# A change to a kernel

A Trainium2 kernel in raw Bass. Each change is traced through the code before it is run; then its result is given, and at the end why.

## The inputs

From the reference program:

~~~python
D_MODEL = 1024
BATCH = 1
SEQ = 512
DEPTH = 2
CHUNK = 64
HEAD_DIM = 64
ROPE_THETA = 10000.0
RMS_EPS = 1e-6
A_Q_HEADS = 8
A_KV_HEADS = 2
A_WINDOW = 128
A_WINDOW_CHUNKS = A_WINDOW // CHUNK
B_HEADS = 4
B_LEFT_CHUNKS = 8
REL_CLIP = 128
C_HEADS = 4
C_BLOCK = 128
D_FF = 2816
CONV_WIDTH = 3
A_Q = A_Q_HEADS * HEAD_DIM
A_KV = A_KV_HEADS * HEAD_DIM
B_HD = B_HEADS * HEAD_DIM
C_HD = C_HEADS * HEAD_DIM
IN_SPLITS = [A_Q, A_KV, A_KV, B_HD, B_HD, B_HD, C_HD, C_HD, C_HD, C_HEADS]
N_IN = sum(IN_SPLITS)
N_BRANCH = 3
kernel_name = "hybrid_gated_swa_chunkrel_fox_convglu"
_drawn_inputs = setup_inputs
def setup_inputs(seed: int = 0) -> dict:
    key = jax.random.key(seed)
    ks = jax.random.split(key, 20)
    f32 = jnp.float32
    def nrm(k, shape, scale):
        return jax.random.normal(k, shape, f32) * scale
    L = DEPTH
    return {
        "x": nrm(ks[0], (BATCH, SEQ, D_MODEL), 1.0),
        "norm1_g": 1.0 + nrm(ks[1], (L, D_MODEL), 0.02),
        "w_in": nrm(ks[2], (L, D_MODEL, N_IN), D_MODEL ** -0.5),
        "b_f": 3.0 + nrm(ks[3], (L, C_HEADS), 0.5),
        "sinks": nrm(ks[4], (L, A_Q_HEADS), 0.5),
        "rel_bias": nrm(ks[5], (L, B_HEADS, 2 * REL_CLIP + 1), 0.1),
        "w_gate": nrm(ks[6], (L, D_MODEL, N_BRANCH * D_MODEL), D_MODEL ** -0.5),
        "b_gate": nrm(ks[7], (L, N_BRANCH * D_MODEL), 0.02),
        "w_br_a": nrm(ks[8], (L, A_Q, D_MODEL), A_Q ** -0.5),
        "w_br_b": nrm(ks[9], (L, B_HD, D_MODEL), B_HD ** -0.5),
        "w_br_c": nrm(ks[10], (L, C_HD, D_MODEL), C_HD ** -0.5),
        "w_out": nrm(ks[11], (L, D_MODEL, D_MODEL), D_MODEL ** -0.5),
        "norm2_g": 1.0 + nrm(ks[12], (L, D_MODEL), 0.02),
        "w_up": nrm(ks[13], (L, D_MODEL, 2 * D_FF), D_MODEL ** -0.5),
        "conv_w": nrm(ks[14], (L, CONV_WIDTH, 2 * D_FF), CONV_WIDTH ** -0.5),
        "conv_b": nrm(ks[15], (L, 2 * D_FF), 0.02),
        "w_down": nrm(ks[16], (L, D_FF, D_MODEL), D_FF ** -0.5),
        "final_g": 1.0 + nrm(ks[17], (D_MODEL,), 0.02),
    }
def setup_inputs(seed=0):
    import zlib
    import numpy as np
    out = dict(_drawn_inputs(seed))
    spreads = {}
    factors = {'norm1_g': 5.404,
     'sinks': 8.0,
     'rel_bias': 6.722,
     'b_gate': 8.0,
     'norm2_g': 2.786,
     'final_g': 2.873}
    for name, (base, spread) in spreads.items():
        noise = np.random.default_rng([zlib.crc32(name.encode()), seed]).standard_normal(out[name].shape)
        drawn = base * np.exp(spread * noise) if base else spread * noise
        out[name] = __import__('jax').numpy.asarray(drawn.astype(out[name].dtype))
    for name, factor in factors.items():
        out[name] = (out[name] * factor).astype(out[name].dtype)
    return out
~~~

## The kernel

This version passes the check below. Parts that the changes do not touch are left out, as marked.

~~~python
from contextlib import ExitStack
import concourse.bass as bass
import numpy as np
from concourse import mybir
F32 = mybir.dt.float32
F32R = mybir.dt.float32r
ACT = mybir.ActivationFunctionType
ALU = mybir.AluOpType
P = 128
L = 2
S = 512
D = 1024
C = D // P
T = S // P
HD = 64
Q_SCALE = HD ** -0.5
EPS = 1e-6
A_PAIRS, B_PAIRS, C_PAIRS = 4, 2, 2
PAIRS = A_PAIRS + B_PAIRS + C_PAIRS
REL_CLIP = 128
# ... lines 21 to 28 stand in the diff
RAW = 4
SPL = 2
SLOT = 8 * P
# ... lines 32 to 35 left out
MIX = WIN + GATES + WOUT
NMIX = len(MIX)
NUP = 2 * FF
NDOWN = 2 * 2 * C
UNITS = NMIX + NUP + NDOWN
PROJ_K = (A_PAIRS, B_PAIRS, C_PAIRS)
PROJ_K0 = (0, A_PAIRS, A_PAIRS + B_PAIRS)
Q_WIN = {0: 0, 1: 1, 2: 2, 3: 3, 6: 4, 7: 5, 12: 6, 13: 7}
# ... lines 44 to 60 left out
NPROB = TURN + 1
# ... lines 62 to 67 left out
def steps_per_unit():
    last_a = NA + PV
    done = [0 if u < 6 else min(last_a, round(last_a * (u - 6) / 13)) for u in range(20)]
    done += [last_a + min(NSTEP - NA, round((NSTEP - NA) * (u - 19) / 24)) for u in range(20, NMIX)]
    first = [0] + done[:-1]
# ... lines 73 to 89 left out
NBANK = 4
# ... lines 91 to 101 left out
        for part in range(2):
# ... lines 103 to 107 left out
    return np.concatenate([parts[n] for n in CONST_AT], 1).astype(np.float32)
# ... lines 109 to 137 left out
    def __init__(self, sem, per_layer, head=0):
        self.sem, self.per_layer, self.head = sem, per_layer, head
    def at(self, layer, n):
        return layer * self.per_layer + (n + 1 + self.head)
def build(nc, A):
    with ExitStack() as ctx:
        def sb(name, shape, dt=F32):
            return ctx.enter_context(nc.sbuf_tensor(name, shape, dt))
        def ps(name):
            return ctx.enter_context(nc.psum_tensor(name, [P, S], F32))
        def sem(name):
            return ctx.enter_context(nc.semaphore(name))
# ... lines 150 to 153 left out
        act2 = sb("act2", [P, HALVES[0], 2, S], F32R)
# ... lines 155 to 157 left out
        raw = sb("raw", [P, RAW, SLOT])
        whi = sb("whi", [P, SPL, SLOT], F32R)
        wlo = sb("wlo", [P, SPL, SLOT], F32R)
        rt = sb("rt", [P, S])
        tab = sb("tab", [P, 2, S])
        fq = sb("fq", [P, 4, S], F32R)
        fk = sb("fk", [P, S], F32R)
        rel = sb("rel", [P, 4, S])
        prob = [sb(f"prob{i}", [P, S]) for i in range(NPROB)]
        probT = sb("probT", [P, 2, TURNED])
        v_odd = sb("v_odd", [P, CHUNKS // 2 - 1, P])
        tmp = [sb(f"tmp{i}", [P, S]) for i in range(2)]
        consts = sb("consts", [P, CONST_COLS])
        def const(name):
            at, n = CONST_AT[name]
            return consts[:, at:at + n]
# ... lines 174 to 180 stand in the diff
        gate_b = sb("gate_b", [P, 3 * C])
        wf = sb("wf", [P, C, 4])
        wf_g = sb("wf_g", [P, C, 4])
        blank = sb("blank", [P, 2 * P], F32R)
        stat = sb("stat", [P, 2, T])
        mx = sb("mx", [P, 8])
        nmx = sb("nmx", [P, 8])
        sums = sb("sums", [P, 8])
        sink_e = sb("sink_e", [P, 8])
        rsum = sb("rsum", [P, 8])
# ... lines 191 to 203 stand in the diff
        acc = [q[:, m, :] for m in range(6)] + [k[:, 0, :], v[:, 0].rearrange("p t d -> p (t d)")]
        MERGED_AT = [0, 1, 2, 3, 4, 5, 8, 9]
        def pair(x):
            return x.rearrange("p (i n) -> p i n", i=2)
        ka_st = act2[:, PAIRS:PAIRS + 2]
# ... lines 209 to 222 left out
        bank = [ps(f"dense{i}") for i in range(NBANK)]
        bank_s = [ps("scores0"), ps("scores1")]
        bank_t = ps("turned")
        bank_y = ps("branch")
        bank_r = [bank_s[0], bank_s[1], bank_t, bank_y]
        raw_in = [sem(f"raw_in{i}") for i in range(RAW)]
# ... lines 229 to 243 left out
        w_lo = signal("w_lo", UNITS, RAW)
        used = signal("used", UNITS, SPL)
        group = signal("group", 12)
        h_mid = signal("h_mid", C)
        h_new = signal("h_new", 2 * C, C)
# ... lines 249 to 251 left out
        ssum_done = signal("ssum_done", 2 * C, C)
# ... lines 253 to 297 left out
        hp = signal("hp", 2 * FF)
# ... lines 299 to 303 left out
        silu = signal("silu", FF)
        glu = signal("glu", FF)
        glu_hi = signal("glu_hi", FF)
        glu_lo = signal("glu_lo", FF, 2)
        f_blank = sem("f_blank")
# ... lines 309 to 326 stand in the diff
        def wait_alone(eng, name, sem_, value):
            eng.wait_ge(sem_, value)
            eng.sem_inc(past_wait[name], 1)
        def gain(row, m):
            return gains[:, dsl(row * C + m, 1)]
# ... lines 332 to 340 left out
        for n_, u_ in enumerate(MIX):
            for kind_, c_, g_ in AHEAD[n_]:
                freed[g_] = (v_done, c_) if kind_ == "v" else freed[g_ - NBANK]
            for i_, g_ in enumerate(INSIDE[n_]):
# ... lines 345 to 351 left out
                else:
                    freed[g_] = (h_new, u_[1])
        block = ctx.enter_context(nc.Block())
# ... lines 355 to 367 stand in the diff
            def load_x(c):
                sp.dma_start(h[:, c, :], A["x"][:, c, :]).then_inc(x_in_s[c], 16)
            load_x(1)
            load_x(3)
            sp.dma_start(raw[:, 0, SLOT // 2:SLOT], A["w_in"][0, 0, :, SLOT // 2:SLOT]).then_inc(raw_in[0], 16)
# ... lines 373 to 383 left out
            def load_second():
                for i in range(2):
                    cols = slice(i * (SLOT // 2), (i + 1) * (SLOT // 2))
# ... lines 387 to 391 left out
            def load_next_first(l):
                sp.wait_ge(w_lo.sem, w_lo.at(l, UNITS - RAW))
                sp.dma_start(raw[:, 0, :], A["w_in"][l + 1, 0]).then_inc(raw_in[0], 16)
            def load_up(l, f, s, chunk):
                back = RAW if not isinstance(f, int) or f >= 2 else 2
                wait_alone(sp, "sp", w_lo.sem, w_lo.at(l, NMIX + f - back))
                sp.dma_start(raw[:, s, :], A["w_up"][l, dsl(chunk, 1)].rearrange("u p n -> p (u n)")).then_inc(raw_in[s], 16)
            def load_up_pair(l, half, j, jj):
                f = UP0[half] + 2 * j
                for i in range(2):
# ... lines 402 to 408 stand in the diff
                    sp.dma_start(raw[:, s, 0:cols], A[f"w_down{half}"][l, 2 * m + part]).then_inc(raw_in[s], 16)
            def load_layer_head(l):
                sp.wait_ge(scores.sem, scores.at(l, -1))
                sp.dma_start(tab[:, :, :], A["rotary"]).then_inc(tab_in, 16)
                sp.wait_ge(wf_s.sem, wf_s.at(l, -1))
                sp.dma_start(wf[:, :, :], A["w_f"][l]).then_inc(wf_in, 16)
                sp.wait_ge(gate_t.sem, gate_t.at(l, -1))
                sp.dma_start(small[:, :], A["small"][l]).then_inc(small_in, 16)
            def place_forget(l):
                sp.wait_ge(f_lo.sem, f_lo.at(l, 0))
                sp.wait_ge(f_blank, 1)
                for i in range(2):
                    for f in range(4):
                        row = F_ROW[f] + i
                        sp.dma_start(fq[row:row + 1, f, :].bitcast(F32), f_part[i][f:f + 1, :].bitcast(F32)).then_inc(f_rows, 16)
                    for s in range(2):
                        row = F_ROW[s] + 2 + i
                        sp.dma_start(fk[row:row + 33:32, :].bitcast(F32), f_part[i][s:s + 3:2, :].bitcast(F32)).then_inc(f_rows, 16)
# ... lines 427 to 441 stand in the diff
                        load_second()
                    elif n > 0:
                        load_mixer(l, n)
                    if l == 0 and n == 2:
                        sp.dma_start(consts[:, :], A["consts"]).then_inc(const_in, 16)
# ... lines 447 to 452 left out
                for half in range(2):
                    for j in range(2):
                        load_up_pair(l, half, j, j)
# ... lines 456 to 473 stand in the diff
            pe.sem_inc(used.sem, used.head)
            pe.sem_inc(turned.sem, turned.head)
# ... lines 476 to 478 left out
            def split_mm(out, col, s, xhi, xlo, start, stop, m=P):
                a, b = whi[:, s, col:col + m], wlo[:, s, col:col + m]
                mm(out, a, xhi, start=start, stop=False)
                mm(out, a, xlo, start=False, stop=False)
                return mm(out, b, xhi, start=False, stop=stop)
# ... lines 484 to 616 left out
            def mixer_unit(l, n):
                u, s = MIX[n], n % SPL
                tiles = mixer_tiles(u)
# ... lines 620 to 626 left out
                done = 0
# ... lines 628 to 663 left out
            def up_pair(l, half, j, jj, first):
                f = UP0[half] + 2 * j
                for i in range(2):
                    pe.wait_ge(w_lo.sem, w_lo.at(l, NMIX + f + i))
                    lead = first and half == 0
                    if not isinstance(j, int) or j >= 2:
                        before = (hp, 2 * (PAIR0[half] + j) + i - NBANK)
                    else:
                        before = (h_mid if half else h_new, C - NBANK + 2 * j + i)
# ... lines 673 to 679 stand in the diff
                        pe.wait_ge(hp.sem, hp.at(l, 2 * (PAIR0[half] + HALVES[half]) - NBANK + m))
                    elif part == 0:
                        done = (h_mid.sem, h_mid.at(l, m - NBANK)) if half == 0 else (h_new.sem, h_new.at(l, C + m - NBANK))
                        pe.wait_ge(*done)
                    for c in range(nk):
                        ch = part * nk + c
                        if m == 0:
                            pe.wait_ge(glu_lo.sem, glu_lo.at(l, PAIR0[half] + ch))
# ... lines 688 to 759 stand in the diff
            for l in range(L):
                for n in range(NMIX):
# ... lines 762 to 765 left out
                for half in range(2):
                    for j in range(2):
                        up_pair(l, half, j, j, j == 0)
# ... lines 769 to 778 stand in the diff
            act.sem_inc(p_t.sem, p_t.head)
            act.sem_inc(gate_t.sem, gate_t.head)
            def split_hi(l, n, s, r, arrived, cols):
                act.wait_ge(raw_in[r], arrived)
                act.wait_ge(used.sem, used.at(l, n - SPL))
                fn(whi[:, s, 0:cols], raw[:, r, 0:cols], ACT.Copy).then_inc(w_hi.sem, 1)
            def split_hi_mixer(l, n):
                split_hi(l, n, n % SPL, raw_slot(n), raw_value(l, n), unit_cols(MIX[n]))
            def split_hi_ffn(l, f, r, cols):
                split_hi(l, NMIX + f, r % SPL, r, raw_value_ffn(l, f, r), cols)
# ... lines 789 to 791 left out
            def square(m, ready, free_sq):
                act.wait_ge(h_new.sem, ready)
                if free_sq is not None:
                    act.wait_ge(ssum_done.sem, free_sq)
                fn(sq[m % 2][:, :], h[:, m, :], ACT.Square).then_inc(sq_done.sem, 1)
# ... lines 797 to 816 left out
            def first_square(c):
                if c >= 2:
                    act.wait_ge(ssum_done.sem, c - 1)
                to = ssum if c == 0 else sq[c % 2]
# ... lines 821 to 842 left out
            def split_qk_hi(l, item):
                kind, c, s, to = item
# ... lines 845 to 857 left out
            def step_exp_a(l, i):
# ... lines 859 to 862 left out
                for s in range(2):
                    last = fn(prob[i % NPROB][:, s * P:s * P + w], bank_s[i % 2][:, s * P:s * P + w], ACT.Exp,
                              bias=nmx[:, r + s:r + s + 1], accum_out=sums[:, r + s:r + s + 1])
                act.wait_ge(s_sink.sem, s_sink.at(l, i))
                fn(sink_e[:, r:r + 2], sink_e[:, r:r + 2], ACT.Exp).then_inc(s_exp.sem, 1)
            def step_exp(l, i):
# ... lines 869 to 873 left out
                fn(prob[i % NPROB][:, 0:w], prob[i % NPROB][:, 0:w], ACT.Exp, bias=nmx[:, r:r + 1],
                   accum_out=sums[:, r:r + 1]).then_inc(s_exp.sem, 1)
# ... lines 876 to 901 left out
            def rotate(l, n):
# ... lines 903 to 906 left out
                scale = Q_SCALE if n in Q_WIN else 1.0
# ... lines 908 to 931 left out
            def conv_tap2(l, i, jj, pair):
                act.wait_ge(hp.sem, hp.at(l, 2 * pair + i))
                act.wait_ge(glu_lo.sem, glu_lo.at(l, pair - 2))
                fn(cv[i][jj], hpad[i][jj][:, 2:HP], ACT.Identity, scale=cpar(l, i * FF + pair, 2),
                   bias=cpar(l, i * FF + pair, 3)).then_inc(tap2.sem, 1)
            def up_pair(l, half, j, jj, before):
# ... lines 938 to 943 left out
                if before:
                    gated(l, half, j - 1, 1 - jj)
            def gated(l, half, j, jj):
                pair = PAIR0[half] + j
                conv_tap2(l, 1, jj, pair)
                act.wait_ge(tap0.sem, tap0.at(l, 2 * pair))
# ... lines 950 to 978 stand in the diff
                        split_hi_ffn(l, 0, 0, SLOT)
                    elif (l, n) == (0, 0):
                        act.wait_ge(second_in, 16)
                        fn(whi[:, 1, 0:SLOT // 2], raw[:, 1, 0:SLOT // 2], ACT.Copy).then_inc(second_hi, 1)
                        act.wait_ge(raw_in[1], 16)
                        fn(whi[:, 1, SLOT // 2:SLOT], raw[:, 1, SLOT // 2:SLOT], ACT.Copy).then_inc(w_hi.sem, 1)
# ... lines 985 to 1016 left out
                for half in range(2):
# ... lines 1018 to 1022 left out
                        root(l, 1)
                    up_pair(l, half, 1, 1, True)
# ... lines 1025 to 1079 stand in the diff
            dve.sem_inc(w_lo.sem, w_lo.head)
            dve.sem_inc(s_max.sem, s_max.head)
# ... lines 1082 to 1085 left out
            dve.sem_inc(glu_lo.sem, glu_lo.head)
# ... lines 1087 to 1105 left out
            def split_lo_mixer(l, n):
                split_lo(l, n, n % SPL, raw_slot(n), unit_cols(MIX[n]))
            def split_lo_ffn(l, f, r, cols):
                split_lo(l, NMIX + f, r % SPL, r, cols)
# ... lines 1110 to 1144 left out
            def split_qk_lo(l, n, item):
                kind, c, s, to = item
# ... lines 1147 to 1257 left out
            def after(l, n):
# ... lines 1259 to 1264 left out
                if u[0] == "win":
                    i = u[1]
                    if i in ROPE:
                        scale = Q_SCALE if i in Q_WIN else 1.0
# ... lines 1269 to 1317 left out
            def hp_evac(l, half, i, j, jj):
                dve.wait_ge(used.sem, used.at(l, NMIX + UP0[half] + 2 * j + i))
                ve.tensor_tensor(hpad[i][jj][:, 2:HP], bank[2 * jj + i][:, :], rt[:, :], ALU.mult).then_inc(hp.sem, 1)
            def taps(l, half, i, j, jj):
                pair = PAIR0[half] + j
                e = 2 * pair + i
                dve.wait_ge(tap2.sem, tap2.at(l, e))
                ve.scalar_tensor_tensor(out=cv[i][jj], in0=hpad[i][jj][:, 1:HP - 1], scalar=cpar(l, i * FF + pair, 1),
                                        in1=cv[i][jj], op0=ALU.mult, op1=ALU.add).then_inc(tap1.sem, 1)
                dve.wait_ge(tap1.sem, tap1.at(l, e))
                ve.scalar_tensor_tensor(out=cv[i][jj], in0=hpad[i][jj][:, 0:S], scalar=cpar(l, i * FF + pair, 0),
                                        in1=cv[i][jj], op0=ALU.mult, op1=ALU.add).then_inc(tap0.sem, 1)
            def gated(l, half, j, jj):
                pair = PAIR0[half] + j
                taps(l, half, 1, j, jj)
                dve.wait_ge(tanh.sem, tanh.at(l, pair))
                ve.scalar_tensor_tensor(out=th[jj], in0=th[jj], scalar=1.0, in1=cv[0][jj],
                                        op0=ALU.add, op1=ALU.mult).then_inc(silu.sem, 1)
                dve.wait_ge(silu.sem, silu.at(l, pair))
                dve.wait_ge(tap0.sem, tap0.at(l, 2 * pair + 1))
                ve.scalar_tensor_tensor(out=th[jj], in0=th[jj], scalar=0.5, in1=cv[1][jj],
                                        op0=ALU.mult, op1=ALU.mult).then_inc(glu.sem, 1)
            def gated_lo(l, half, j, jj):
                pair = PAIR0[half] + j
                dve.wait_ge(glu_hi.sem, glu_hi.at(l, pair))
# ... lines 1343 to 1349 stand in the diff
                                 ALU.add).then_inc(h_new.sem if half else h_mid.sem, 1)
            def up_pair(l, half, j, jj, before, before2):
# ... lines 1352 to 1366 left out
                if before:
                    gated(l, half, j - 1, 1 - jj)
                if before or half == 1:
                    hp_evac(l, half, 0, j, jj)
# ... lines 1371 to 1399 stand in the diff
            for l in range(L):
                for n in range(NMIX):
                    if n + 1 == NMIX:
                        split_lo_ffn(l, 0, 0, SLOT)
                    elif (l, n) == (0, 0):
                        dve.wait_ge(second_hi, 1)
                        ve.tensor_tensor(wlo[:, 1, 0:SLOT // 2], raw[:, 1, 0:SLOT // 2],
                                         whi[:, 1, 0:SLOT // 2].bitcast(F32), ALU.subtract).then_inc(second_lo, 1)
# ... lines 1408 to 1458 left out
                for half in range(2):
                    last = HALVES[half] - 1
                    up_pair(l, half, 0, 0, False, False)
                    up_pair(l, half, 1, 1, True, False)
# ... lines 1463 to 1473 stand in the diff
                            gated_lo(l, half, last - 1, 0)
                            taps(l, half, 0, last, 1)
                            hp_evac(l, half, 1, last, 1)
                        if u == 1:
                            gated(l, half, last, 1)
                        if u == 2:
                            gated_lo(l, half, last, 1)
# ... lines 1481 to 1512 stand in the diff
                if m == 0:
                    wait_alone(pool, "pool", sq_done.sem, ready)
                    nc.gpsimd.tensor_copy(ssum[:, :], sq[0][:, :]).then_inc(ssum_done.sem, 1)
                else:
                    pool.wait_ge(sq_done.sem, ready)
                    pool.wait_ge(ssum_done.sem, own)
                    nc.gpsimd.tensor_tensor(ssum[:, :], ssum[:, :], sq[m % 2][:, :], ALU.add).then_inc(ssum_done.sem, 1)
            zeros = k[:, 4, 0:2 * P]
            nc.gpsimd.memset(zeros, 0.0).then_inc(wf_zero, 1)
            pool.wait_ge(wf_zero, 1)
# ... lines 1523 to 1536 stand in the diff
    a = {name: np.ascontiguousarray(x) for name, x in inputs.items()}
    def chunks(x):
        x = x.reshape(*x.shape[:-1], -1, P)
        return np.moveaxis(x, -1, 0)
    norms = np.stack([a["norm1_g"], a["norm2_g"]], 1).reshape(2 * L, D)
# ... lines 1542 to 1550 left out
    def tiles(w, cols):
        w = w.reshape(L, w.shape[1] // P, P, w.shape[2] // cols, cols)
        return w.transpose(0, 3, 2, 1, 4).reshape(L, w.shape[3], P, -1)
    heads = [h * HD + i for p in range(A_PAIRS) for h in (p, p + A_PAIRS) for i in range(HD)]
    w_in = np.concatenate([a["w_in"][:, :, heads], a["w_in"][:, :, len(heads):18 * P]], 2)
    w_f = a["w_in"][:, :, 18 * P:18 * P + 4].reshape(L, C, P, 4).swapaxes(1, 2)
# ... lines 1557 to 1572 stand in the diff
    }
    nc = bacc.Bacc("TRN2", target_bir_lowering=False, num_devices=1, dynamic_dma_scratch_size=1024)
    aps = {}
# ... lines 1576 to 1582 stand in the diff
~~~

## The check

Each version is built for the chip and then run in the instruction-level simulator with its race detector on. The run must end, and the outputs must be finite and agree with the reference within bounds. A version can fail by a data race, a semaphore race, a deadlock, NaN or inf, wrong values, a read of memory that it has not written, or a refusal by the build. The simulator fills memory that was never written with NaN and refuses most reads of bytes that still belong to an earlier tile.

## Change 1, to the kernel above

~~~diff
--- before.py
+++ after.py
@@ -21,8 +21,6 @@
 D_FF = 2816
 FF = D_FF // P
 HALVES = (12, 10)
-LAST_GROUPS = HALVES[1] // 2
-LAST_UNITS = 2 * LAST_GROUPS
 NEG = -1e30
 LOWEST = -3e38
 WARM = 19
@@ -174,7 +172,7 @@
         ident, mean = const("ident"), const("mean")
         mask_b, mask_c = const("mask_b"), const("mask_c")
         frow, own_half, eps = const("frow"), const("own_half"), const("eps")
-        first = sb("first", [P, SLOT // 2 + 2 * L * C])
+        first = sb("first", [P, SLOT // 2 + (2 * L + 1) * C])
         gains = first[:, SLOT // 2:]
         conv = sb("conv", [P, L * 2 * FF * 4])
         small = sb("small", [P, 3 * C + 9])
@@ -191,13 +189,10 @@
         nsink = sb("nsink", [P, 4])
         hi_f = hg[:, 0].bitcast(F32)
         x_in = q[:, :, :].rearrange("p c s -> p (c s)").rearrange("p (t d) -> p t d", t=T)
-        out_st = x_in
+        y_out = q
         sq = [probT[:, i, 0:S] for i in range(2)]
         ssum = prob[2]
         f_lin, f_aux, f_min, f_cum = prob[0], prob[1], prob[2], probT[:, 0, 0:S]
-        y_sum = [[prob[t][:, :] for t in range(T)], [rel[:, t, :] for t in range(T)]]
-        y_gained = [out_st[:, t, 0:S] for t in range(T)]
-        gain_row, junk = tab[:, :, :].rearrange("p i s -> p (i s)"), tmp[0][:, :]
         rot, vt = tmp, tmp[1]
         q_st = [act2[:, p] for p in range(PAIRS)]
         f_part = [act2[0:4, PAIRS - 1, i, :] for i in range(2)]
@@ -309,18 +304,17 @@
         f_rows = sem("f_rows")
         wf_zero = sem("wf_zero")
         fin_mm = sem("fin_mm")
-        fin_tr = sem("fin_tr")
-        fin_res = sem("fin_res")
-        fin_sum = sem("fin_sum")
+        fin_h = sem("fin_h")
         fin_sq = sem("fin_sq")
-        fin_left = sem("fin_left")
-        fin_bias = sem("fin_bias")
-        fin_yg = sem("fin_yg")
+        fin_add = sem("fin_add")
+        fin_ms = sem("fin_ms")
         fin_root = sem("fin_root")
         fin_rec = sem("fin_rec")
-        gain_row_in = sem("gain_row_in")
+        fin_rt = sem("fin_rt")
+        fin_copy = sem("fin_copy")
+        fin_g = sem("fin_g")
         o_fin_v = sem("o_fin_v")
-        o_fin_a = sem("o_fin_a")
+        o_fin_p = sem("o_fin_p")
         stored = sem("stored")
         dsl = bass.ds
         past_wait = {e: sem(f"past_wait_{e}") for e in ("sp", "dve", "pool")}
@@ -355,13 +349,15 @@
         UP0 = (0, 2 * HALVES[0] + 2 * C)
         DOWN0 = (2 * HALVES[0], 2 * FF + 2 * C)
         PAIR0 = (0, HALVES[0])
-        def down_order(half):
+        def down_order(half, last=False):
             u = 0
-            for m4 in range(0, C, 4):
+            for block_of in (range(0, 4), range(4, C - 1), range(C - 1, C)) if last else (range(0, 4), range(4, C)):
                 for part in range(2):
-                    for m in range(m4, m4 + 4):
+                    for m in block_of:
                         yield u, m, part
                         u += 1
+        NDOWN_LAST = 2 * (C - 1)
+        SIDES = [slice(0, 2 * P), slice(2 * P, S)]
         @block.sync
         def _(sp):
             sp.dma_start(first[:, :], A["first"]).then_inc(half_in, 16)
@@ -402,7 +398,7 @@
                     load_up(l, f + i, (2 * jj + i) % RAW, i * FF + PAIR0[half] + j)
             def load_down(l, half):
                 cols = HALVES[half] // 2 * P
-                for u, m, part in down_order(half):
+                for u, m, part in down_order(half, (l, half) == (L - 1, 1)):
                     f = DOWN0[half] + u
                     s = f % RAW
                     sp.wait_ge(w_lo.sem, w_lo.at(l, NMIX + f - RAW))
@@ -427,15 +423,6 @@
             def load_rel(l):
                 sp.wait_ge(s_neg.sem, s_neg.at(l, -1))
                 sp.dma_start(rel[:, :, :], A["rel"][l]).then_inc(relrow_in, 16)
-            def load_down_last(l):
-                for u in range(LAST_UNITS):
-                    f = DOWN0[1] + u
-                    s = f % RAW
-                    sp.wait_ge(w_lo.sem, w_lo.at(l, NMIX + f - RAW))
-                    sp.dma_start(raw[:, s, :], A["w_down_last"][u]).then_inc(raw_in[s], 16)
-                    if u == RAW:
-                        sp.wait_ge(used.sem, used.at(l, NMIX + DOWN0[1] - 1))
-                        sp.dma_start(gain_row, A["gain_row"]).then_inc(gain_row_in, 16)
             for l in range(L):
                 for n in range(NMIX):
                     if (l, n) == (0, 1):
@@ -456,18 +443,18 @@
                     with sp.Fori(1, HALVES[half] // 2) as it:
                         for jj in range(2):
                             load_up_pair(l, half, it * 2 + jj, jj)
-                    if (l, half) == (L - 1, 1):
-                        load_down_last(l)
-                    else:
-                        load_down(l, half)
+                    load_down(l, half)
                 if l + 1 < L:
                     load_next_first(l)
-            for t in range(T):
-                for half in range(1 if t == T - 1 else 0, 2):
-                    sp.wait_ge(o_fin_v if half else o_fin_a, t + 1)
-                    sp.dma_start(A["out"][0, t * P:(t + 1) * P, half * S:(half + 1) * S],
-                                 out_st[:, t, half * S:(half + 1) * S]).then_inc(stored, 16)
-            sp.wait_ge(stored, 2 * T * 16)
+            def store(signal_, count, m0, m1, side):
+                sp.wait_ge(signal_, count)
+                sp.dma_start(A["out"][m0:m1, :, SIDES[side]].rearrange("c p s -> p c s"),
+                             y_out[:, m0:m1, SIDES[side]]).then_inc(stored, 16)
+            store(o_fin_v, 1, 5, C, 0)
+            store(o_fin_p, 1, 0, 5, 0)
+            store(o_fin_v, 2, 0, 3, 1)
+            store(o_fin_v, 3, 3, 6, 1)
+            sp.wait_ge(stored, 5 * 16)
         @block.tensor
         def _(pe):
             mm = nc.tensor.matmul
@@ -673,7 +660,10 @@
                     up_unit(l, i, before, 2 * jj + i, first=lead and i == 0)
             def down(l, half):
                 nk = HALVES[half] // 2
-                for u, m, part in down_order(half):
+                last_half = (l, half) == (L - 1, 1)
+                for u, m, part in down_order(half, last_half):
+                    if last_half and m == C - 1:
+                        continue
                     f = DOWN0[half] + u
                     pe.wait_ge(w_lo.sem, w_lo.at(l, NMIX + f))
                     if part == 0 and m < NBANK:
@@ -688,72 +678,36 @@
                         last = split_mm(bank[m % 4][:, :], c * P, f % SPL, act2[:, ch, 0, :], act2[:, ch, 1, :],
                                         part == 0 and c == 0, part == 1 and c == nk - 1)
                     last.then_inc(used.sem, 1)
-            def turn_residual(t, dh):
-                if dh == 1:
-                    pe.wait_ge(fin_res, t + 1)
-                for c in range(4):
-                    last = nc.tensor.transpose(bank_r[t][:, c * P:(c + 1) * P],
-                                               h[:, 4 * dh + c, t * P:(t + 1) * P], ident[:, :])
-                last.then_inc(fin_tr, 1)
-            def down_last(l):
-                def tile(dh, g, t, last_g):
-                    s = (DOWN0[1] + dh * LAST_GROUPS + g) % SPL
-                    for c in range(2):
-                        ch = 2 * g + c
-                        if dh == 0 and t == 0:
-                            pe.wait_ge(glu_lo.sem, glu_lo.at(l, PAIR0[1] + ch))
-                        a, b = whi[:, s, c * S:(c + 1) * S], wlo[:, s, c * S:(c + 1) * S]
-                        a_hi, a_lo = act2[:, ch, 0, t * P:(t + 1) * P], act2[:, ch, 1, t * P:(t + 1) * P]
-                        mm(bank[t][:, :], a_hi, a, start=ch == 0, stop=False)
-                        mm(bank[t][:, :], a_hi, b, start=False, stop=False)
-                        last = mm(bank[t][:, :], a_lo, a, start=False, stop=last_g and c == 1)
-                    return last
-                def half_tile(dh, g, t, side):
-                    s = (DOWN0[1] + dh * LAST_GROUPS + g) % SPL
-                    to = bank_r[0][:, 0:2 * P] if side else bank[t][:, 0:2 * P]
-                    for c in range(2):
-                        ch, at = 2 * g + c, c * S + side * 2 * P
-                        a, b = whi[:, s, at:at + 2 * P], wlo[:, s, at:at + 2 * P]
-                        a_hi, a_lo = act2[:, ch, 0, t * P:(t + 1) * P], act2[:, ch, 1, t * P:(t + 1) * P]
-                        mm(to, a_hi, a, start=side == 1 and c == 0, stop=False)
-                        mm(to, a_hi, b, start=False, stop=False)
-                        last = mm(to, a_lo, a, start=False, stop=c == 1)
-                    return last
-                for u in range(LAST_GROUPS):
-                    pe.wait_ge(w_lo.sem, w_lo.at(l, NMIX + DOWN0[1] + u))
-                    for t in range(T):
-                        if u == 0:
-                            pe.wait_ge(hp.sem, hp.at(l, 2 * FF - NBANK + t))
-                        last = tile(0, u, t, u == LAST_GROUPS - 1)
-                        if u == LAST_GROUPS - 1 and t < T - 1:
-                            last.then_inc(fin_mm, 1)
-                    last.then_inc(used.sem, 1)
-                    if u == 1:
-                        pe.wait_ge(h_mid.sem, h_mid.at(l, C - 1))
-                        for t in range(T):
-                            turn_residual(t, 0)
-                for u in range(LAST_GROUPS - 2):
-                    pe.wait_ge(w_lo.sem, w_lo.at(l, NMIX + DOWN0[1] + LAST_GROUPS + u))
-                    for t in range(T):
-                        if u == 0:
-                            pe.wait_ge(fin_sum, t + 1)
-                        last = tile(1, u, t, False)
-                    last.then_inc(used.sem, 1)
-                    if u == 1:
-                        for t in range(T):
-                            turn_residual(t, 1)
-                pe.wait_ge(w_lo.sem, w_lo.at(l, NMIX + DOWN0[1] + 2 * LAST_GROUPS - 2))
-                for t in range(2):
-                    tile(1, LAST_GROUPS - 2, t, False)
-                pe.wait_ge(w_lo.sem, w_lo.at(l, NMIX + DOWN0[1] + 2 * LAST_GROUPS - 1))
-                for t in range(T):
-                    if t >= 2:
-                        tile(1, LAST_GROUPS - 2, t, False)
-                    if t < T - 1:
-                        tile(1, LAST_GROUPS - 1, t, True).then_inc(fin_mm, 1)
-                pe.wait_ge(fin_res, T + 1)
+            def token_means(side):
+                pe.wait_ge(fin_add, side + 1)
+                for t in (2 * side, 2 * side + 1):
+                    last = mm(bank_t[:, t:t + 1], ssum[:, t * P:(t + 1) * P], mean[:, 0:1], start=True, stop=True)
+                last.then_inc(fin_ms, 1)
+            def spread_factors(side):
+                pe.wait_ge(fin_rec, side + 1)
+                for t in (2 * side, 2 * side + 1):
+                    last = nc.tensor.transpose(bank_y[:, t * P:(t + 1) * P], stat[:, 1, t:t + 1].to_broadcast([P, P]),
+                                               ident[:, :])
+                last.then_inc(fin_rt, 1)
+            def down_last_chunk(l):
+                nk = HALVES[1] // 2
+                pe.wait_ge(h_new.sem, h_new.at(l, C + C - 1 - NBANK))
                 for side in range(2):
-                    half_tile(1, LAST_GROUPS - 1, T - 1, side).then_inc(fin_mm, 1)
+                    to = bank_r[0][:, 0:2 * P] if side else bank[(C - 1) % NBANK][:, 0:2 * P]
+                    for part in range(2):
+                        f = DOWN0[1] + NDOWN_LAST + part
+                        if side == 0:
+                            pe.wait_ge(w_lo.sem, w_lo.at(l, NMIX + f))
+                        for c in range(nk):
+                            ch = part * nk + c
+                            last = split_mm(to, c * P, f % SPL, act2[:, ch, 0, SIDES[side]], act2[:, ch, 1, SIDES[side]],
+                                            part == 0 and c == 0, part == 1 and c == nk - 1)
+                            if (side, part, c) == (1, 1, 1):
+                                token_means(0)
+                    last.then_inc(fin_mm, 1)
+                spread_factors(0)
+                token_means(1)
+                spread_factors(1)
             pe.wait_ge(wf_zero, 2)
             for _ in range(WARM):
                 mm(bank_t[0:32, 0:2 * P], blank[:, 0:32], blank[:, :], start=True, stop=True)
@@ -769,10 +723,9 @@
                     with pe.Fori(1, HALVES[half] // 2) as it:
                         for jj in range(2):
                             up_pair(l, half, it * 2 + jj, jj, False)
+                    down(l, half)
                     if (l, half) == (L - 1, 1):
-                        down_last(l)
-                    else:
-                        down(l, half)
+                        down_last_chunk(l)
         @block.scalar
         def _(act):
             fn = nc.scalar.activation
@@ -950,29 +903,10 @@
                 fn(th[jj], cv[0][jj], ACT.Tanh, scale=0.5).then_inc(tanh.sem, 1)
                 act.wait_ge(glu.sem, glu.at(l, pair))
                 fn(act2[:, dsl(j, 1), 0, :].rearrange("p c s -> p (c s)"), th[jj], ACT.Copy).then_inc(glu_hi.sem, 1)
-            def down_last(l, last):
-                for u in range(LAST_UNITS):
-                    f = DOWN0[1] + u
-                    split_hi_ffn(l, f, f % RAW, SLOT)
-                    if u == 0:
-                        conv_tap2(l, 0, 1, PAIR0[1] + last)
-                    if u == 1:
-                        gated(l, 1, last, 1)
-                    if u == 2:
-                        fn(stat[:, 1, 0:1], eps, ACT.Sqrt)
-                    if u in (3, LAST_GROUPS + 2):
-                        dh = u // LAST_GROUPS
-                        if dh == 0:
-                            act.wait_ge(used.sem, used.at(l, NMIX + DOWN0[1] - 1))
-                        for t in range(T):
-                            act.wait_ge(fin_tr, dh * T + t + 1)
-                            fn(y_sum[dh][t], bank_r[t][:, :], ACT.Copy).then_inc(fin_res, 1)
-                    if u == LAST_GROUPS + 1:
-                        for t in range(T):
-                            act.wait_ge(fin_sum, t + 1)
-                            if t > 0:
-                                act.wait_ge(fin_sq, t)
-                            fn(junk, y_sum[0][t], ACT.Square, accum_out=mx[:, t:t + 1]).then_inc(fin_sq, 1)
+            def final_chunk(l, m):
+                act.wait_ge(h_new.sem, h_new.at(l, C + m))
+                fn(y_out[:, m, :], h[:, m, :], ACT.Copy, scale=gain(2 * L, m)).then_inc(fin_g, 1)
+                square(m, h_new.at(l, C + m), ssum_done.at(l, C + m - 2) if m >= 2 else None)
             for l in range(L):
                 for n in range(NMIX):
                     if n + 1 == NMIX:
@@ -1025,55 +959,43 @@
                     with act.Fori(1, HALVES[half] // 2) as it:
                         for jj in range(2):
                             up_pair(l, half, it * 2 + jj, jj, True)
-                    if (l, half) == (L - 1, 1):
-                        down_last(l, last)
-                        continue
                     cols = HALVES[half] // 2 * P
                     done = [None, None]
-                    for u, m, part in down_order(half):
+                    last_half = (l, half) == (L - 1, 1)
+                    for u, m, part in down_order(half, last_half):
                         f = DOWN0[half] + u
                         split_hi_ffn(l, f, f % RAW, cols)
+                        if last_half and u == 2:
+                            fn(stat[:, 1, 0:1], eps, ACT.Sqrt)
                         if u == 0:
                             conv_tap2(l, 0, 1, PAIR0[half] + last)
                         if u == 1:
                             gated(l, half, last, 1)
-                        if half == 1 and done[0] is not None:
+                        if last_half and done[0] is not None:
+                            final_chunk(l, done[0])
+                        elif half == 1 and done[0] is not None:
                             norm_chunk(l, 1, done[0])
                         done = [done[1], m if part == 1 else None]
-                    if half == 1:
-                        if l + 1 < L:
-                            split_hi_mixer(l + 1, 0)
+                    if half == 1 and not last_half:
+                        split_hi_mixer(l + 1, 0)
                         norm_chunk(l, 1, C - 2)
                         norm_chunk(l, 1, C - 1)
-            def final_out(t):
-                act.wait_ge(fin_rec, t + 1)
-                fn(out_st[:, t, 0:S], y_gained[t], ACT.Copy, scale=stat[:, 1, t:t + 1]).then_inc(o_fin_a, 1)
-            act.wait_ge(fin_bias, 1)
-            act.wait_ge(fin_yg, T)
-            for t in range(T - 1):
-                act.wait_ge(fin_sum, T + t + 1)
-                fn(junk, y_sum[1][t], ACT.Square, accum_out=nmx[:, t:t + 1]).then_inc(fin_sq, 1)
-                act.wait_ge(fin_sq, T + t + 1)
-                fn(stat[:, 0, t:t + 1], nmx[:, t:t + 1], ACT.Sqrt, scale=1.0 / D,
-                   bias=sums[:, t:t + 1]).then_inc(fin_root, 1)
-                if t > 0:
-                    final_out(t - 1)
-            t = T - 1
-            act.wait_ge(fin_sum, 2 * T)
-            fn(junk[:, 0:2 * P], y_sum[1][t][:, 0:2 * P], ACT.Square, accum_out=mx[:, T:T + 1]).then_inc(fin_sq, 1)
-            act.wait_ge(fin_sq, 2 * T)
-            fn(mx[:, T + 1:T + 2], mx[:, T:T + 1], ACT.Identity, scale=1.0 / D,
-               bias=sums[:, t:t + 1]).then_inc(fin_left, 1)
-            final_out(t - 1)
-            act.wait_ge(fin_sum, 2 * T + 1)
-            fn(junk[:, 2 * P:S], y_sum[1][t][:, 2 * P:S], ACT.Square, accum_out=nmx[:, t:t + 1]).then_inc(fin_sq, 1)
-            act.wait_ge(fin_left, 1)
-            act.wait_ge(fin_sq, 2 * T + 1)
-            fn(stat[:, 0, t:t + 1], nmx[:, t:t + 1], ACT.Sqrt, scale=1.0 / D,
-               bias=mx[:, T + 1:T + 2]).then_inc(fin_root, 1)
-            final_out(t)
-            act.wait_ge(o_fin_a, T)
-            act.dma_start(A["out"][0, t * P:(t + 1) * P, 0:S], out_st[:, t, 0:S]).then_inc(stored, 16)
+            for side in range(2):
+                cols = SIDES[side]
+                act.wait_ge(fin_h, side + 1)
+                act.wait_ge(ssum_done.sem, ssum_done.at(L - 1, 2 * C - 3))
+                fn(sq[(C - 1) % 2][:, cols], h[:, C - 1, cols], ACT.Square).then_inc(fin_sq, 1)
+                fn(y_out[:, C - 1, cols], h[:, C - 1, cols], ACT.Copy, scale=gain(2 * L, C - 1)).then_inc(fin_g, 1)
+                act.wait_ge(fin_ms, side + 1)
+                fn(stat[:, 0, 2 * side:2 * side + 2], bank_t[:, 2 * side:2 * side + 2], ACT.Sqrt,
+                   bias=eps).then_inc(fin_root, 1)
+                if side == 0:
+                    act.wait_ge(fin_rt, 1)
+                    fn(rt[:, cols], bank_y[:, cols], ACT.Copy).then_inc(fin_copy, 1)
+            act.wait_ge(fin_rt, 2)
+            fn(rt[:, cols], bank_y[:, cols], ACT.Copy).then_inc(fin_copy, 1)
+            act.wait_ge(o_fin_p, 2)
+            act.dma_start(A["out"][6:C, :, cols].rearrange("c p s -> p c s"), y_out[:, 6:C, cols]).then_inc(stored, 16)
         @block.vector
         def _(dve):
             ve = nc.vector
@@ -1343,7 +1265,7 @@
                 to = act2[:, dsl(j, 1), :, :].rearrange("p c i s -> p (c i) s")
                 ve.tensor_tensor(to[:, 1, :], th[jj], to[:, 0, :].bitcast(F32), ALU.subtract).then_inc(glu_lo.sem, 1)
             def down_evac(l, half, u, m):
-                if half == 1 and m > 0:
+                if half == 1 and m > 0 and l + 1 < L:
                     norm_lo(l, C + m - 1, m - 1, 2 * l + 2)
                 dve.wait_ge(used.sem, used.at(l, NMIX + DOWN0[half] + u))
                 ve.tensor_tensor(h[:, m, :], h[:, m, :], bank[m % NBANK][:, :],
@@ -1371,29 +1293,6 @@
                 else:
                     reciprocal_rms(l, 1)
                     ve.memset(pads[:, :, 0:2], 0.0).then_inc(pad0.sem, 1)
-            def down_last(l, last):
-                for u in range(LAST_UNITS):
-                    f = DOWN0[1] + u
-                    split_lo_ffn(l, f, f % RAW, SLOT)
-                    if u == 0:
-                        gated_lo(l, 1, last - 1, 0)
-                        taps(l, 1, 0, last, 1)
-                        hp_evac(l, 1, 1, last, 1)
-                    if u == 1:
-                        gated(l, 1, last, 1)
-                    if u == 2:
-                        gated_lo(l, 1, last, 1)
-                    if u == LAST_GROUPS:
-                        for t in range(T):
-                            if t < T - 1:
-                                dve.wait_ge(fin_mm, t + 1)
-                            else:
-                                dve.wait_ge(used.sem, used.at(l, NMIX + f - 1))
-                            dve.wait_ge(fin_res, t + 1)
-                            ve.tensor_tensor(y_sum[0][t], y_sum[0][t], bank[t][:, :],
-                                             ALU.add).then_inc(fin_sum, 1)
-                dve.wait_ge(fin_sq, T)
-                ve.tensor_scalar(sums[:, 0:T], mx[:, 0:T], 1.0 / D, eps, ALU.mult, ALU.add).then_inc(fin_bias, 1)
             def halve_gate_bias(l):
                 dve.wait_ge(small_in, 16 * l + 16)
                 ve.tensor_scalar(gate_b[:, :], small[:, 0:3 * C], 0.5, None, ALU.mult).then_inc(half_b.sem, 1)
@@ -1463,11 +1362,9 @@
                     with dve.Fori(1, HALVES[half] // 2) as it:
                         for jj in range(2):
                             up_pair(l, half, it * 2 + jj, jj, True, True)
-                    if (l, half) == (L - 1, 1):
-                        down_last(l, last)
-                        continue
                     done = None
-                    for u, m, part in down_order(half):
+                    last_half = (l, half) == (L - 1, 1)
+                    for u, m, part in down_order(half, last_half):
                         f = DOWN0[half] + u
                         split_lo_ffn(l, f, f % RAW, HALVES[half] // 2 * P)
                         if u == 0:
@@ -1481,32 +1378,35 @@
                         if done is not None:
                             down_evac(l, half, u - 1, done)
                         done = m if part == 1 else None
-                    if half == 1:
-                        if l + 1 < L:
-                            split_lo_mixer(l + 1, 0)
+                    if half == 1 and not last_half:
+                        split_lo_mixer(l + 1, 0)
                         down_evac(l, half, 2 * C - 1, C - 1)
                         norm_lo(l, 2 * C - 1, C - 1, 2 * l + 2)
-            def final_out(t):
-                dve.wait_ge(fin_root, t + 1)
-                ve.reciprocal(stat[:, 1, t:t + 1], stat[:, 0, t:t + 1]).then_inc(fin_rec, 1)
-                dve.wait_ge(fin_rec, t + 1)
-                ve.scalar_tensor_tensor(out=out_st[:, t, S:2 * S], in0=y_sum[1][t], scalar=stat[:, 1, t:t + 1],
-                                        in1=gain_row[:, S:2 * S], op0=ALU.mult, op1=ALU.mult).then_inc(o_fin_v, 1)
-            for t in range(T - 1):
-                dve.wait_ge(fin_mm, T - 1 + t + 1)
-                dve.wait_ge(fin_res, T + t + 1)
-                ve.tensor_tensor(y_sum[1][t], y_sum[1][t], bank[t][:, :], ALU.add).then_inc(fin_sum, 1)
-                if t > 0:
-                    final_out(t - 1)
-            dve.wait_ge(fin_res, 2 * T)
-            for side in range(2):
-                dve.wait_ge(fin_mm, 2 * T - 1 + side)
-                to = y_sum[1][T - 1][:, 2 * P:S] if side else y_sum[1][T - 1]
-                ve.tensor_tensor(to, to, bank_r[0][:, 0:2 * P] if side else bank[T - 1][:, :],
-                                 ALU.add).then_inc(fin_sum, 1)
-                if side == 0:
-                    final_out(T - 2)
-            final_out(T - 1)
+            def last_chunk(side):
+                cols = SIDES[side]
+                dve.wait_ge(fin_mm, side + 1)
+                ve.tensor_tensor(h[:, C - 1, cols], h[:, C - 1, cols],
+                                 bank_r[0][:, 0:2 * P] if side else bank[(C - 1) % NBANK][:, 0:2 * P],
+                                 ALU.add).then_inc(fin_h, 1)
+                dve.wait_ge(fin_sq, side + 1)
+                dve.wait_ge(ssum_done.sem, ssum_done.at(L - 1, 2 * C - 2))
+                ve.tensor_tensor(ssum[:, cols], ssum[:, cols], sq[(C - 1) % 2][:, cols], ALU.add).then_inc(fin_add, 1)
+            def token_factors(side):
+                dve.wait_ge(fin_root, side + 1)
+                ve.reciprocal(stat[:, 1, 2 * side:2 * side + 2], stat[:, 0, 2 * side:2 * side + 2]).then_inc(fin_rec, 1)
+            def final_out(side, m0, m1):
+                dve.wait_ge(fin_rt, side + 1)
+                dve.wait_ge(fin_g, C + side)
+                part = y_out[:, m0:m1, SIDES[side]]
+                ve.tensor_tensor(part, part, bank_y[:, SIDES[side]].unsqueeze(1).to_broadcast([P, m1 - m0, 2 * P]),
+                                 ALU.mult).then_inc(o_fin_v, 1)
+            last_chunk(0)
+            token_factors(0)
+            last_chunk(1)
+            final_out(0, 5, C)
+            token_factors(1)
+            final_out(1, 0, 3)
+            final_out(1, 3, 6)
         @block.gpsimd
         def _(pool):
             def add_square(m, ready, own):
@@ -1523,14 +1423,15 @@
             nc.gpsimd.tensor_copy(blank[:, :], zeros).then_inc(wf_zero, 1)
             for l in range(L):
                 for e in range(2):
-                    if (l, e) == (L - 1, 1):
-                        continue
-                    for m in range(C):
+                    for m in range(C - 1 if (l, e) == (L - 1, 1) else C):
                         add_square(m, sq_done.at(l, e * C + m), ssum_done.at(l, e * C + m - 1))
-            pool.wait_ge(gain_row_in, 16)
-            for t in range(T):
-                pool.wait_ge(fin_sum, t + 1)
-                nc.gpsimd.tensor_tensor(y_gained[t], y_sum[0][t], gain_row[:, 0:S], ALU.mult).then_inc(fin_yg, 1)
+            for side, chunks_ in ((0, range(0, 5)), (1, range(6, C))):
+                pool.wait_ge(fin_copy, side + 1)
+                pool.wait_ge(fin_g, C + side)
+                for m in chunks_:
+                    part = y_out[:, m, SIDES[side]]
+                    last = nc.gpsimd.tensor_tensor(part, part, rt[:, SIDES[side]], ALU.mult)
+                last.then_inc(o_fin_p, 1)
 def kernel(**inputs):
     import concourse.bacc as bacc
     from concourse.bass_utils import run_bass_kernel_spmd
@@ -1557,16 +1458,14 @@
     down = tiles(a["w_down"], P).reshape(L, C, P, FF, P)
     halves = [down[:, :, :, 0:HALVES[0]], down[:, :, :, HALVES[0]:]]
     downs = [d.reshape(L, C, P, 2, -1).swapaxes(2, 3).reshape(L, 2 * C, P, -1) for d in halves]
-    last = a["w_down"][L - 1, HALVES[0] * P:].reshape(LAST_GROUPS, 2, P, 2, S)
-    last = last.transpose(3, 0, 2, 1, 4).reshape(LAST_UNITS, P, 2 * S)
     arrays = {
         "x": chunks(a["x"][0]).swapaxes(1, 2),
         "w_in": tiles(w_in, P), "w_f": w_f, "w_gate": tiles(a["w_gate"], P),
         "w_br_a": tiles(a["w_br_a"][:, heads], 2 * P), "w_br_b": tiles(a["w_br_b"], 2 * P),
         "w_br_c": tiles(a["w_br_c"], 2 * P), "w_out": tiles(a["w_out"], P), "w_up": tiles(a["w_up"], P),
-        "w_down0": downs[0], "w_down1": downs[1], "w_down_last": last,
-        "first": np.concatenate([tiles(w_in, P)[0, 0, :, 0:SLOT // 2], chunks(norms).reshape(P, -1)], 1),
-        "gain_row": np.broadcast_to(a["final_g"], (P, D)),
+        "w_down0": downs[0], "w_down1": downs[1],
+        "first": np.concatenate([tiles(w_in, P)[0, 0, :, 0:SLOT // 2], chunks(norms).reshape(P, -1),
+                                 chunks(a["final_g"])], 1),
         "conv": conv, "small": small,
         "rel": np.moveaxis(a["rel_bias"][:, :, distance], 1, 2),
         "consts": const_array(), "rotary": rotary_table(),
@@ -1576,7 +1475,7 @@
     for name, x in arrays.items():
         arrays[name] = np.ascontiguousarray(x)
         aps[name] = nc.dram_tensor(f"in_{name}", x.shape, F32, kind="ExternalInput").ap()
-    aps["out"] = nc.dram_tensor("out_0", (1, S, D), F32, kind="ExternalOutput").ap()
+    aps["out"] = nc.dram_tensor("out_0", (C, P, S), F32, kind="ExternalOutput").ap()
     build(nc, aps)
     r = run_bass_kernel_spmd(nc, [{f"in_{n}": x for n, x in arrays.items()}], core_ids=[0])
-    return r.results[0]["out_0"]
+    return np.ascontiguousarray(r.results[0]["out_0"].reshape(1, D, S).swapaxes(1, 2))
~~~

### Trace

1. Hunks in order.
 - `LAST_GROUPS`, `LAST_UNITS` go. `first` grows by C columns (8 fp32, 32 bytes).
 - `out_st`, `y_sum`, `y_gained`, `gain_row`, `junk` go; `y_out = q` comes.
 - New semaphores: `fin_h`, `fin_add`, `fin_ms`, `fin_rt`, `fin_copy`, `fin_g`, `o_fin_p`. Seven go.
 - `down_order` gets `last`; `NDOWN_LAST` and `SIDES` come.
 - SP: `load_down` also for the last half, five `stored` increments.
 - PE: `down` skips m == 7; `down_last_chunk`, `token_means` (bank_t), `spread_factors` (bank_y).
 - ACT: `final_chunk`, the tail over two sides, a DMA.
 - DVE: `down_evac` without `norm_lo` for the last layer, then the tail.
 - Pool: seven squares of the last norm, then products.
 - Host: `first` gains `final_g`; out is (C, P, S), transposed back.

2. `down_order(half, True)`: m 0..3 part 0 (u 0..3), part 1 (u 4..7), m 4..6 part 0 (u 8..10), part 1 (u 11..13), m 7 as u 14, 15. `NDOWN_LAST` = 14 matches. Without `last`, the blocks 0..3 and 4..7 reproduce the old order. SP, ACT, DVE and PE pass the same condition, so all agree.

3. `used` counts. The PE skips m 7 with `continue`, so units 14 and 15 give no `used`. Who waits on them? `split_hi` of unit n waits `used.at(l, n - SPL)`; u = 15 waits on u = 13, which is given. `down_evac` for m = 6 waits on u 13. No later unit exists, since l = L-1. Closed.

4. The old tail held bank_r for residuals; now bank 3 (`(C-1) % NBANK`) holds side 0 and bank_r[0] = scores0 holds side 1. Bank 3 was last used by m = 3, evacuated with `h_new.at(l, C+3)`; the PE waits `h_new.at(l, C + C - 1 - NBANK)` = C+3. Scores0's last readers belong to layer 1 attention, long before. Side 1 starts with `start=True` at part 0, c 0. Both sides write columns 0:256 of different banks, so the DVE read of bank 3 during side 1 meets no PE write in that bank.

5. PE `down` for m 4..6 part 0: `done = h_new.at(l, C + m - 4)`, branch `elif part == 0`. m 4 waits h_new of m 0. DVE does evac of m 0 after u 5's split (done set at u 4, evacuated at u 5). PE at u 8 needs split u 8, which DVE does after evac m 3 at u 8 (split first, then evac). No cycle: evac m 3 at loop u = 8 waits `used` u 7.

6. DVE last evac: m 6 has part 1 at u 13, so done is 6 at u = 14, whose loop body runs split 14 and then `down_evac(u - 1 = 13, 6)`. At u = 15, done was set to None at u 14 (part 0 of m 7). After u 15, done = 7 and is not used; `last_chunk` does it. `split_lo` 14 waits `w_hi` 14, which ACT gives before its delays.
 ACT's `done = [done[1], m if part == 1 else None]`: at u the head is from u-2. m 6 set at u 13, moved at u 14, run at u 15 as `final_chunk(l, 6)`. Every m 0..6 is run: m 0 at u 6, m 3 at u 9, m 4 (u 11) at u 13, m 5 at u 14, m 6 at u 15. m 7 at u 15 would wait for a later loop.

7. After the loop, the ACT text reads:
 `if half == 1 and not last_half: split_hi_mixer(l + 1, 0)` and then, in the diff, the two lines `norm_chunk(l, 1, C - 2)` and `norm_chunk(l, 1, C - 1)`. Question: are they inside the guard? In the old code they stand one level under `if half == 1:`, at the same depth as `if l + 1 < L:`; that depth is 24 spaces. The new `split_hi_mixer` stands at 24 too, beside them. So all three are guarded. Closed.

8. `final_chunk(l, m)`: it waits `h_new.at(l, C+m)`, copies h*gain into `y_out` (q chunk m). Is q free? q chunks 0..5 serve `acc`, and `x_in` is a view of q. Its readers in layer 1's mixer end with the `merged_hi` copies and the `m_lo` products; the up phase follows through `h_new` and `hg_lo`. Aliases of q in the FFN (`hpad`, `pads`) would matter; where those views are defined is left out. The old `out_st = x_in` was a view of the same q, and `y_gained[t]` wrote `out_st[:, t, 0:S]` (q chunks 0, 2, 4, 6) from Pool after `fin_sum`, which came only after u = `LAST_GROUPS`, past `gated` at u 1 and `gated_lo` at u 2. The new first write is at u 6 on ACT, after `h_new` of m 0, which DVE issues after its u 2 work. The same kind of lateness holds; chunks 1, 3, 5, 7 were written by DVE in the old tail.

9. Gain: `gain(2 * L, m)` is column 4*8 + m, in `gains` of 5*8 columns. `first` holds SLOT//2 + 40; the host concatenates 512 + 32 + 8. `chunks(a["final_g"])` reshapes (1024) to (8, 128) and moves to (128, 8). DMA shapes match. ACT with a [P,1] pointer scale is legal.

10. `square(m, ...)`: `sq_done` at e = 1 layer 1: m 0..6, and Pool adds seven through `add_square`. Its count: `ssum_done.at(l, C+m-2)`. `ssum` = prob[2], `sq` = probT, both idle in the FFN as in layer 0. Pool's m = 0 copy overwrites `ssum` only after `sq_done` of m 0; earlier readers of `ssum` (mean matmuls of norm 2) ended in the first up unit. ACT's sq[0] at m 0 has free_sq None, and the previous readers are the Pool adds of e = 0, which precede the root.

11. Tail squares: sq[1] (7 % 2) was last used by m 5; ACT waits `ssum_done.at(L-1, 2C-3 = 13)`, which is e = 1, m = 5. Right. DVE's add waits `fin_sq` and `ssum_done.at(..., 14)`, m = 6. Right. DVE adds columns of `ssum` side 0 while Pool is finished. `fin_add` counts 1, 2.

12. `fin_g` counts. ACT in order: seven from `final_chunk`, then one per side: 8 after side 0, 9 after side 1. Waits `C + side` = 8 and 9. One engine, strict FIFO on ScalarE, completing in order; the 8th is met by the side 0 copy. Right.

13. Deadlock in the PE tail: `token_means(0)` sits inside side 1, part 1, c 1. It needs `fin_add` 1, from DVE `last_chunk(0)`, needing `fin_mm` 1 and ACT's side 0 square. ACT needs `fin_h` 1. Fine. Inside the group, matmuls go to bank_t, another bank than scores0, so `start=True` there clears only bank_t. `last` in the loop remains the split_mm result since `token_means` has its own local.
 ACT side 0: waits `fin_ms` 1, sqrt, then `fin_rt` 1: PE `spread_factors(0)` after side 1's matmuls, needing `fin_rec` 1 from `token_factors(0)`, which DVE runs before `last_chunk(1)`. Fine. DVE `last_chunk(1)` then needs `fin_mm` 2 and `fin_sq` 2 from ACT side 1, which follows ACT's copy of side 0; that needs `fin_rt` 1, which needs only earlier work. PE `token_means(1)` waits `fin_add` 2, ACT then gives `fin_root` 2. DVE `final_out(0, 5, C)` waits `fin_rt` 1 and `fin_g` 8. Then `token_factors(1)` and `spread_factors(1)`. No cycle.

14. PSUM conflicts in the tail. bank_t: PE writes columns 2, 3 at `token_means(1)` with ACT's read of columns 0:2 in the same bank. PE waits `fin_add` 2, which follows `fin_sq` 2; ACT issues that after its side 0 sqrt in FIFO order. Ordered. bank_y: `spread_factors(0)` gives `fin_rt` 1, then ACT copies bank_y columns 0:256 and DVE `final_out(0, 5, C)` reads the same columns through a broadcast. Question: does anything order these two? Both wait on `fin_rt` 1 alone at first. DVE, however, must pass `last_chunk(1)`, which waits `fin_sq` 2, issued by ACT after the copy; it also waits `fin_g` 9? No, `C + 0` = 8. `fin_sq` 2 completes after the ACT copy on its FIFO. Ordered.
 For side 1: `spread_factors(1)` writes bank_y while DVE might still read side 0; PE waits `fin_rec` 2, from `token_factors(1)`, issued after `final_out(0, 5, C)` on DVE's FIFO. Ordered against PE. Then ACT's copy of side 1 waits `fin_rt` 2, and DVE `final_out(1, 0, 3)` waits `fin_rt` 2 and `fin_g` 9, the latter long done. Both engines read bank_y columns 256:512, all four quadrants, released by the same increment.

15. Does a line order those? ACT after `fin_rt` 2: `fn(rt[:, cols], bank_y[:, cols], ACT.Copy)`. DVE: `dve.wait_ge(fin_rt, 2)` then a tensor_tensor with in1 = bank_y. No `fin_copy` wait on DVE; Pool alone waits `fin_copy`. The Trainium skill's PSUM page states that a ScalarE read with a VectorE read on one bank and quadrant raises `PSUM_COLLISION`. Whether the check counts two reads is the question: a race detector for data flags a pair with at least one write, and reads of the same bytes leave no ordering fault in values. The list of the check names a bank conflict among races. The printed passing code gives one comparison: the old `half_tile` kept PE writes and DVE reads in separate banks, which speaks to write against read only.

16. Remaining data pairs. `rt`: ACT's side 0 write over the norm factor of FFN 2; its reader `hp_evac` on DVE finished before `h_new`. Pool reads `rt` side 0 columns, ACT writes side 1: disjoint. `y_out`: Pool side 0 chunks 0..4, DVE 5..7; side 1 DVE 0..5, Pool 6..7. All 16 regions are covered. Stores: o_fin_v 1 → 5:8 side 0; o_fin_p 1 → 0:5; o_fin_v 2 → 0:3 side 1; 3 → 3:6; ACT's o_fin_p 2 → 6:8. Five stores, 80. Pool's `last.then_inc` covers only the last of its five products; Pool cores may finish at their own rate, yet completion joins all eight and each core runs in order, so the last implies the earlier.

17. Operands. `token_means`: `ssum` fp32 stationary [P,128], `mean[:, 0:1]` moving, out [P,1]; `mean` holding 1/D is const, lines left out. `stat[:, 1, t:t+1].to_broadcast([P, P])` into a transpose with fp32 `ident`: out[i, j] = in[j, i] = factor of token j, as wanted. DVE has one PSUM input, the other SBUF; legal. Stat columns: sqrt then reciprocal per side, two columns; the u 2 warm-up Sqrt writes `stat[:, 1, 0:1]` on ACT, long before. `q` is plain F32 or not is unseen; `x_in` was its fp32 view without a bitcast, so plain F32 follows. DRAM rearrange `c p s -> p c s` matches the SBUF slice. The down unit width 5*128 = 640 fits SLOT 1024.

18. Weighing: counts, slots and coverage close. The riskiest access is the shared bank_y read of side 1 by ACT and DVE, unordered by any printed line. It is a read against a read, so values hold, and a race detector is expected to stay quiet unless it models the bank rule for two reads. The forecast is a pass, with a bank conflict as the principal alternative.

Verdict before the run: it passes the check (chance of passing: 72 in 100).

### Result

The version failed with a data race.

~~~text
PsumBankConflict: PSUM bank conflict (core 0): DVE READ(branch) and the earlier Activation READ(branch) both use PSUM bank 7, partitions 0-31, and nothing orders them: the earlier instruction is Activation instruction #1004 and engine DVE is only synchronized with Activation instructions through #1003.
Prior Instruction I-9750 : ACT Activation wait:S[fin_rt]>=2 out=[dt.float32@rt_set+256:[[512, 128], [1, 256]]] in=[dt.float32@branch_set+256:[[512, 128], [1, 256]], 0, 1, 0] func=ActivationFunctionType.Copy  update:S[fin_copy]++1
Current Instruction I-13011 : DVE TensorTensor wait:S[fin_g]>=9 out=[dt.float32@q_set+256:[[4096, 128], [512, 3], [1, 256]]] in=[dt.float32@q_set+256:[[4096, 128], [512, 3], [1, 256]], dt.float32@branch_set+256:[[512, 128], [0, 3], [1, 256]]] op=AluOpType.mult  update:S[o_fin_v]++1
~~~

## Trying a fix

Step 15 found it: Activation #1004, I-9750, is the side 1 copy of `bank_y`; DVE I-13011, `final_out(1, 0, 3)`, is ordered only through #1003. DVE must await that copy, so `final_out` needs `fin_copy` at `side + 1`, covering both sides and implying `fin_rt`.

~~~diff
--- before.py
+++ after.py
@@ -1396,5 +1396,5 @@
                 ve.reciprocal(stat[:, 1, 2 * side:2 * side + 2], stat[:, 0, 2 * side:2 * side + 2]).then_inc(fin_rec, 1)
             def final_out(side, m0, m1):
-                dve.wait_ge(fin_rt, side + 1)
+                dve.wait_ge(fin_copy, side + 1)
                 dve.wait_ge(fin_g, C + side)
                 part = y_out[:, m0:m1, SIDES[side]]
~~~

Each copy waits for `fin_rt` at the same count, so `fin_copy` orders DVE behind both the transposes and the Activation read. No cycle arises: the side 1 copy needs `fin_rt` 2, hence `fin_rec` 2, which DVE gives before `final_out(1, 0, 3)`. Increments and slots stay as they were. What remains is a fault later in the run, in the last products or stores, or wrong values, which the stopped run could not show. Chance of passing: 90 in 100.

The patched version passed the check.

The run confirms that the `fin_copy` wait removes the conflict, and no second fault shows; the patched version was not run on a chip. The patch cures the fault by adding the missing order. It gives up the overlap of DVE's side 1 products with ACT's copy. At side 0 it adds no order, since `last_chunk(1)` already puts DVE behind that copy. Reading `rt` in `final_out` under the same wait would also do.

## Why change 1 failed

The deciding rule is the Trainium skill's PSUM rule: no two engines on one bank and quadrant at once, reads against reads included. Before the change, ACT read residuals from `bank_r` and DVE read sums from `bank`; DVE took `bank_r[0]` only after `fin_res` reached 2 * T. A chip is at risk too: the skill reports `PSUM_COLLISION`, status 1004 and mostly wrong data for overlapping ScalarE and VectorE reads.

The trace in hindsight. Step 14 found the exact pair, "released by the same increment", and step 15 saw that DVE has no `fin_copy` wait and cited the rule. Step 15 then went wrong: "a race detector for data flags a pair with at least one write". That was assumed. Step 15 itself says that a bank conflict is named among races, although the check as printed does not name it. That values hold, as steps 15 and 18 have it, is also false on a chip, where colliding readers mostly get wrong data.

The printed tail was enough to show the fault: after `fin_root` 2 no DVE wait reaches the last ACT copy, and both reads use `bank_y`. Step 18 repeated the error by ranking the conflict below a pass.

Slips without effect: step 1 gives SP five `stored` increments; SP issues four stores, ACT the fifth, and SP waits for all five. Step 1 also says that seven semaphores go, where the diff removes eight. Step 5 says that DVE does the split of u 8 after the evacuation of m 3; in the loop `split_lo_ffn` comes before `down_evac`, as the step's own bracket says.

To carry over. When a change lets two of TensorE, ScalarE and VectorE access one PSUM bank in the same 32-partition quadrant, at whatever columns, look for waits that order the two accesses, because one semaphore that releases both, with nothing else between them, leaves a bank conflict even where both only read.
